# A change to a kernel

A Trainium2 kernel in raw Bass. Each change is traced through the code before it is run; then its result is given, and at the end why.

## The inputs

From the reference program:

~~~python
D_MODEL = 1024
BATCH = 1
SEQ = 512
DEPTH = 1
CHUNK = 64
N_HEADS = D_MODEL // 128
HEAD_DIM = 64
ATT_W = N_HEADS * HEAD_DIM
Q_BLOCK = 128
CONV_C = D_MODEL // 2
CONV_K = 31
PEER_HEADS = 8
PEER_DK = 128
PEER_DHALF = PEER_DK // 2
N_KEYS = 128
N_EXPERTS = N_KEYS * N_KEYS
PEER_TOPK = 16
PEER_BLOCK = 128
ALPHA = (2.0 * DEPTH) ** 0.25
BETA = (8.0 * DEPTH) ** -0.25
LN_EPS = 1e-5
SPLIT_SIZES = (ATT_W, ATT_W, ATT_W, N_HEADS, CONV_C, CONV_C, D_MODEL, D_MODEL)
IN_WIDTH = int(sum(SPLIT_SIZES))
kernel_name = "hybrid_fox_conformer_peer_block"
_drawn_inputs = setup_inputs
def setup_inputs(seed: int = 0) -> dict:
    key = jax.random.key(seed)
    ks = jax.random.split(key, 24)
    f32 = jnp.float32
    nrm = lambda k, shp: jax.random.normal(k, shp, f32)
    L, D = DEPTH, D_MODEL
    return {
        "x": nrm(ks[0], (BATCH, SEQ, D)),
        "c": nrm(ks[1], (BATCH, D)),
        "w_mod": nrm(ks[2], (L, D, 6 * D)) * (0.5 * D ** -0.5),
        "b_mod": nrm(ks[3], (L, 6 * D)) * 0.02,
        "w_in": nrm(ks[4], (L, D, IN_WIDTH)) * D ** -0.5,
        "b_f": jax.random.uniform(ks[5], (L, N_HEADS), f32, 1.0, 5.0),
        "conv_w": nrm(ks[6], (L, CONV_K, CONV_C)) * CONV_K ** -0.5,
        "conv_b": nrm(ks[7], (L, CONV_C)) * 0.02,
        "conv_ln_g": 1.0 + 0.02 * nrm(ks[8], (L, CONV_C)),
        "conv_ln_b": 0.02 * nrm(ks[9], (L, CONV_C)),
        "w_attn_out": nrm(ks[10], (L, ATT_W, D)) * (ATT_W ** -0.5 * BETA),
        "w_conv_out": nrm(ks[11], (L, CONV_C, D)) * (CONV_C ** -0.5 * BETA),
        "w_out": nrm(ks[12], (L, D, D)) * (D ** -0.5 * BETA),
        "ln1_g": 1.0 + 0.02 * nrm(ks[13], (L, D)),
        "ln1_b": 0.02 * nrm(ks[14], (L, D)),
        "peer_wq": nrm(ks[15], (L, D, PEER_HEADS * PEER_DK)) * D ** -0.5,
        "peer_sub_keys": nrm(ks[16], (L, 2, N_KEYS, PEER_DHALF)) * PEER_DHALF ** -0.5,
        "peer_u": nrm(ks[17], (L, N_EXPERTS, D)) * D ** -0.5,
        "peer_v": nrm(ks[18], (L, N_EXPERTS, D)) * BETA,
        "ln2_g": 1.0 + 0.02 * nrm(ks[19], (L, D)),
        "ln2_b": 0.02 * nrm(ks[20], (L, D)),
    }
def setup_inputs(seed=0):
    import zlib
    import numpy as np
    out = dict(_drawn_inputs(seed))
    spreads = {}
    factors = {'conv_b': 3.061, 'conv_ln_g': 3.967, 'conv_ln_b': 4.261, 'ln2_g': 2.835, 'ln2_b': 2.949}
    for name, (base, spread) in spreads.items():
        noise = np.random.default_rng([zlib.crc32(name.encode()), seed]).standard_normal(out[name].shape)
        drawn = base * np.exp(spread * noise) if base else spread * noise
        out[name] = __import__('jax').numpy.asarray(drawn.astype(out[name].dtype))
    for name, factor in factors.items():
        out[name] = (out[name] * factor).astype(out[name].dtype)
    return out
~~~

## The kernel

This version passes the check below. Parts that the changes do not touch are left out, as marked.

~~~python
from contextlib import ExitStack
import concourse.bass as bass
from concourse import mybir
F32 = mybir.dt.float32
F32R = mybir.dt.float32r
I32 = mybir.dt.int32
U32 = mybir.dt.uint32
ALU = mybir.AluOpType
ACT = mybir.ActivationFunctionType
AX = mybir.AxisListType.X
P = 128
D = 1024
T = 512
KD = D // P
TT = T // P
HEADS = 8
DH = 64
AW = HEADS * DH
AT = AW // P
CC = 512
CT = CC // P
TAPS = 31
PH = 8
NK = 128
TOPK = 16
HK = PH * TOPK
MODT = 6 * D // P
EPS = 1e-5
ALPHA = 2.0 ** 0.25
NEG = -3.0e38
HALF = D // 2
Q0, K0, F0, V0, C0, G0 = 0, 4, 8, 9, 13, 21
Y0, O0, W0, NBLK = 37, 45, 53, 61
RAW = 4
SPL = 3
STREAM = [("mod", m) for m in range(16)]
for _n in range(NBLK):
    STREAM.append(("w", _n))
    if G0 <= _n < G0 + 32:
        STREAM.append(("mod", _n - G0 + 16))
AT_STREAM = {e: s for s, e in enumerate(STREAM)}
RECTS = [(0, 1, 16), (1, 1, 8), (2, 2, 5), (4, 4, 3), (8, 8, 1)]
NCAND = sum(na * nb for _, na, nb in RECTS)
CH = NK
GR = 8
LEAD = 16
TB = 64
NTB = T // TB
TOK = 4
NBT = P // TOK
OH = 4
PRE_T, PRE_G, FILL = 12, 4, 8
PER = PRE_T + PRE_G
PRE = TT * PER + FILL
PS = 8
VR = 4
def build(nc, x, cb, b_modc, w_modt, wblk, b_fc, conv_wc, conv_vec, keys_t, u_t, v_tab, rows, out):
    with ExitStack() as ctx:
        KB = 1024
        base = (nc.sbuf_base + 31) // 32 * 32
        def sb(name, shape, dt, kb):
            return nc.alloc_sbuf_tensor_at(name, shape, dt, offset=base + int(kb * KB))
        def sem(name):
            return ctx.enter_context(nc.semaphore(name))
        bank = [ctx.enter_context(nc.psum_tensor(f"bank{i}", [P, 512], F32)) for i in range(8)]
        act_hi = sb("act_hi", [P, KD, T], F32R, 0)
        act_lo = sb("act_lo", [P, KD, T], F32R, 16)
        raw = sb("raw", [P, RAW, D], F32, 32)
        whi = sb("whi", [P, SPL, D], F32R, 48)
        wlo = sb("wlo", [P, SPL, D], F32R, 60)
        xres = sb("xres", [P, TT, D], F32, 72)
        prob = sb("prob", [P, 1280], F32, 72)
        probT = sb("probT", [P, TT, T], F32, 77)
        qa = sb("qa", [DH + 2, HEADS, T], F32, 88)
        ka = sb("ka", [DH + 2, HEADS, T], F32, 104)
# ... lines 76 to 82 left out
        hc = sb("hc", [P, CT, T + TAPS - 1], F32, 132)
# ... lines 84 to 86 left out
        xn = sb("xn", [P, TT, D], F32, 149)
        uraw = sb("uraw", [P, KD, T], F32, 165)
        attT = sb("attT", [P, AT, T], F32, 181)
        frow = sb("frow", [HEADS, 4, T], F32, 189)
        cs = sb("cs", [P, D], F32, 197)
# ... lines 92 to 108 left out
        one = [sb(f"one{i}", [P, 2, TOK, NK], F32, kb) for i, kb in enumerate((184, 188, 112, 116))]
# ... lines 110 to 116 left out
        def small(name, shape, dt):
            n = 4
            for s in shape[1:]:
                n *= s
            t = nc.alloc_sbuf_tensor_at(name, shape, dt, offset=base + cur[0])
            cur[0] += (n + 31) // 32 * 32
            return t
# ... lines 124 to 126 left out
        modc = small("modc", [P, MODT], F32)
# ... lines 128 to 131 left out
        stats = small("stats", [P, TT, 2, 6], F32)
        mv = small("mv", [P, TT, 2], F32)
        sq = small("sq", [P, 4, TT], F32)
        att_s = small("att_s", [P, 4, TT], F32)
        assert cur[0] <= nc.sbuf_usable_end - base, cur[0]
        mask = sb("mask", [P, T], F32, 85.5)
        keys = sb("keys", [P, 2 * NK], F32, 56)
        sv = sb("sv", [P, PH, 2, TOPK], F32, 57)
        si = sb("si", [P, PH, 2, TOPK], U32, 58)
        sif = sb("sif", [P, PH, 2, TOPK], F32, 59)
        cv = sb("cv", [P, PH, TOPK], F32, 68)
        pos = sb("pos", [P, PH, TOPK], U32, 68.5)
        posf = sb("posf", [P, PH, TOPK], F32, 69)
# ... lines 145 to 150 left out
        gates_dram = nc.dram_tensor("gates_by_key", [NTB, P, NK, TB], F32, kind="Internal").ap()
        gel_dram = nc.dram_tensor("gelu_ahead", [PRE // 4, P, 4, T], F32, kind="Internal").ap()
        x1_dram = nc.dram_tensor("x_after_first", [TT, P, D], F32, kind="Internal").ap()
        small_in = sem("small_in")
        x_in = sem("x_in")
        c_in = sem("c_in")
        raw_in = [sem(f"raw_in{i}") for i in range(RAW)]
        raw_free = sem("raw_free")
        blk_hi = sem("blk_hi")
        blk_lo = sem("blk_lo")
        blk_mm = sem("blk_mm")
# ... lines 162 to 164 left out
        const_r = sem("const_r")
        mask_r = sem("mask_r")
        cs_r = sem("cs_r")
        var_r = sem("var_r")
        dev_r = sem("dev_r")
        xn_r = sem("xn_r")
        xT_mm = sem("xT_mm")
        u_raw = sem("u_raw")
        a_hi = sem("a_hi")
        a_lo = sem("a_lo")
# ... lines 175 to 251 left out
            def __init__(self, eng, s):
                self.eng, self.s, self.n, self.turn = eng, s, 0, 0
            def link(self, ins):
                self.n += 1
                ins.then_inc(self.s, 1)
                self.eng.wait_ge(self.s, self.turn + self.n)
                if not isinstance(self.turn, int):
                    self.eng.sem_inc(alone, 1)
        def need(eng, s, value):
            if not isinstance(value, int) or value > 0:
                eng.wait_ge(s, value)
        TILES = list(range(V0)) + list(range(C0, Y0))
        z_bank = {n: (n % 2 if n < V0 else (n - C0) % 2 if n < G0 else (n - G0) % 3) for n in TILES}
        by_dve = [n for n in TILES if n == F0 or (C0 <= n < G0 and (n - C0) % 2 == 0)]
        by_act = [n for n in TILES if n not in by_dve]
        def z_wait(pe, n):
            last = [m for m in TILES if m < n and z_bank[m] == z_bank[n]]
            if last:
                m = last[-1]
                if m in by_dve:
                    pe.wait_ge(z_dve, by_dve.index(m) + 1)
                else:
                    pe.wait_ge(z_act, by_act.index(m) + 1)
        def tri(q):
            return P * q * (q + 1) // 2
        v_half = v_tab.rearrange("(c e) (h d) -> c h e d", e=P, h=2)
        x_pt = x.rearrange("(t p) d -> p t d", p=P)
        NG = CH // GR
        FIRST = (PRE // GR + 2) // 2 * 2
        block = ctx.enter_context(nc.Block())
        @block.sync
        def _(sp):
            sp.dma_start(xres[:], x_pt).then_inc(x_in, 16)
            sp.dma_start(cs[:], cb.broadcast_to([P, D])).then_inc(c_in, 16)
            for dst, src in ((bmod[:], b_modc), (bf[:], b_fc), (convw[:], conv_wc), (convv[:], conv_vec)):
                sp.dma_start(dst, src).then_inc(small_in, 16)
            def stream(s):
                kind, n = STREAM[s]
                if s >= RAW:
                    sp.wait_ge(raw_free, s - RAW + 1)
                sp.dma_start(raw[:, s % RAW, :], w_modt[n] if kind == "mod" else wblk[n]).then_inc(raw_in[s % RAW], 16)
            s_f, s_y = AT_STREAM[("w", C0 + 2)], AT_STREAM[("w", Y0 + 2)]
            for s in range(s_f):
                stream(s)
            sp.wait_ge(f_ready, 1)
            for h in range(HEADS):
                sp.dma_start(qa[DH:DH + 1, h, :], frow[h:h + 1, 0, :]).then_inc(aug_in, 16)
                sp.dma_start(ka[DH + 1:DH + 2, h, :], frow[h:h + 1, 1, :]).then_inc(aug_in, 16)
            for s in range(s_f, s_y):
                stream(s)
            sp.wait_ge(o_mm, HEADS)
            sp.dma_start(xres[:], x_pt).then_inc(x_again, 16)
            for i in range(2):
                sp.dma_start(rows1[:, 1 + i, :], rows[i:i + 1].broadcast_to([P, D])).then_inc(row_in, 16)
            for s in range(s_y, len(STREAM)):
                stream(s)
            sp.wait_ge(const_r, 2)
            for side in range(2):
                sp.dma_start(keys[side * DH:(side + 1) * DH, side * NK:(side + 1) * NK],
                             keys_t[side]).then_inc(small_in, 16)
            def load_u(c, slot):
                need(sp, u_lo, c - RAW + 1)
                src = u_t[c] if isinstance(c, int) else u_t[bass.ds(c, 1)].rearrange("o p d -> (o p) d")
                sp.dma_start(raw[:, slot, :], src).then_inc(u_in[slot], 16)
            def load_v(g, k, half):
                n, c = half * GR + k, GR * g + k
                need(sp, v_lo, 16 * g + n - VR + 1)
                src = v_half[c, half] if isinstance(c, int) else \
                    v_half[bass.ds(c, 1), half].rearrange("o e d -> (o e) d")
                sp.dma_start(vraw[:, n % VR, :], src).then_inc(v_in[n % VR], 16)
            sp.wait_ge(raw_free, len(STREAM))
            def store_gel(m, slot):
                sp.wait_ge(gel_out, 16 * m + 16)
                sp.wait_ge(gel_r, 4 * m + 4)
                dst = gel_dram[m] if isinstance(m, int) else \
                    gel_dram[bass.ds(m, 1)].rearrange("o p c t -> (o p) c t")
                sp.dma_start(dst, gelz[:, 4 * slot:4 * slot + 4, :]).then_inc(gel_out, 16)
            sp.sem_inc(gel_out, 16)
            for c in range(PRE_T):
# ... lines 331 to 347 left out
            def group(g, with_u):
                for k in range(GR):
                    if with_u:
                        load_u(GR * g + LEAD + k, k % RAW)
                    if not isinstance(g, int) or g > 0 or k >= VR:
                        load_v(g, k, 0)
                for k in range(GR):
                    load_v(g, k, 1)
# ... lines 356 to 365 left out
            for i in range(2):
                sp.dma_start(rows2[:, 1 + i, :], rows[2 + i:3 + i].broadcast_to([P, D])).then_inc(fin_in, 16)
            for t in range(TT):
                sp.wait_ge(y_r, t + 1)
# ... lines 370 to 372 left out
        def _(pool):
            ch = Chain(pool, pch)
            ch.link(nc.gpsimd.memset(ident[:], 0.0))
            ch.link(nc.gpsimd.affine_select(out=ident[:], in_=ident[:], compare_op=ALU.not_equal, fill=1.0,
                                            base=0, pattern=[[-1, P]], channel_multiplier=1))
            nc.gpsimd.iota(iota[:], pattern=[[1, NK]], base=0, channel_multiplier=0,
                           allow_small_or_imprecise_dtypes=True)
            nc.gpsimd.memset(consts[:], 1.0 / CC)
            nc.gpsimd.memset(hc[:, :, 0:TAPS - 1], 0.0).then_inc(const_r, 1)
            pool.wait_ge(xn_r, 1)
            ch.link(nc.gpsimd.memset(mask[:], 0.0))
            nc.gpsimd.affine_select(out=mask[:], in_=mask[:], compare_op=ALU.is_ge, fill=NEG,
                                    base=T - P, pattern=[[-1, T]], channel_multiplier=1).then_inc(mask_r, 1)
            i = CT - 1
            pool.wait_ge(small_in, 64)
            pool.wait_ge(hc_r, CT)
            pool.wait_ge(aug_in, 16 * 2 * HEADS)
            ch.link(nc.gpsimd.tensor_scalar(conv[:, i, :], hc[:, i, 0:T], convw[:, i, 0:1], convv[:, 0, i:i + 1],
                                            ALU.mult, ALU.add))
            for k in range(1, TAPS):
                ch.link(nc.gpsimd.tensor_scalar(ptmp[:], hc[:, i, k:k + T], convw[:, i, k:k + 1], None, ALU.mult))
                ch.link(nc.gpsimd.tensor_tensor(conv[:, i, :], conv[:, i, :], ptmp[:], ALU.add))
            pool.nop().then_inc(conv_p, 1)
            pool.wait_ge(x1_r, TT)
            pool.dma_start(x1_dram.rearrange("t p d -> p t d"), xres[:]).then_inc(x1_out, 16)
            pool.wait_ge(blk_mm, NBLK)
            nc.gpsimd.memset(keys[:], 0.0).then_inc(const_r, 1)
            def by_expert(t):
                for h in range(PH):
                    pool.wait_ge(eq_r, 8 * t + (h + 1))
                    nc.gpsimd.tensor_tensor(eq[:, h % 2], eq[:, h % 2],
                                            ecand[:, h, :].unsqueeze(1).broadcast_to([P, TOPK, NCAND]),
                                            ALU.mult).then_inc(eqm_r, 1)
            def by_gate(t):
                for b in range(NBT):
                    pool.wait_ge(one_r, NBT * t + (b + 1))
                    row = one[b % OH][:, 1]
                    nc.gpsimd.tensor_tensor(row, row,
                                            selT[:, 2, b * TOK:(b + 1) * TOK].unsqueeze(2).broadcast_to([P, TOK, NK]),
                                            ALU.mult).then_inc(onem_r, 1)
            by_expert(0)
            with pool.Fori(0, TT - 1) as it:
                by_expert(it + 1)
                by_gate(it)
            by_gate(TT - 1)
            for i in range(2):
                pool.wait_ge(stage_out[i], 16 * (NTB // 2 + 1))
            def load_g(pr, slot):
                need(pool, w_mul, 2 * pr - 2)
                src = gates_dram[:, :, bass.ds(2 * pr, 2), :].rearrange("b p i t -> p b i t")
                pool.dma_start(gring[:, slot], src).then_inc(g_in[slot], 16)
            for pr in range(PRE // 2):
                load_g(pr, pr % 2)
                pool.wait_ge(gel_out, 16 * (pr // 2 + 2))
                pool.dma_start(gback[:, pr % 4], gel_dram[pr // 2, :, 2 * (pr % 2):2 * (pr % 2) + 2, :]
                               ).then_inc(back_in[pr % 4], 16)
            with pool.Fori(PRE // 4, CH // 4) as it:
                load_g(2 * it, 0)
                load_g(2 * it + 1, 1)
        @block.scalar
        def _(act):
            ch = Chain(act, ach)
            def hi(n):
                s = AT_STREAM[("w", n)]
                act.wait_ge(raw_in[s % RAW], 16 * (s // RAW + 1))
                need(act, blk_mm, n - SPL + 1)
                nc.scalar.activation(whi[:, n % SPL, :], raw[:, s % RAW, :], ACT.Copy).then_inc(blk_hi, 1)
            def root(done):
                act.wait_ge(var_r, done)
                nc.scalar.activation(sq[:, 1, :], sq[:, 0, :], ACT.Sqrt).then_inc(dev_r, 1)
            def act_parts(first):
                for kd in range(KD):
                    act.wait_ge(u_raw, first + kd + 1)
                    nc.scalar.activation(act_hi[:, kd, :], uraw[:, kd, :], ACT.Copy).then_inc(a_hi, 1)
            act.wait_ge(c_in, 16)
            nc.scalar.activation(cs[:], cs[:], ACT.Silu).then_inc(cs_r, 1)
            root(1)
            act_parts(0)
            hi(0)
            hi(1)
            for n in range(G0):
                hi(n + 2)
                if n < F0:
                    act.wait_ge(blk_mm, n + 1)
                    dst = qa if n < K0 else ka
                    for r in range(2):
# ... lines 459 to 471 left out
                elif n >= C0 and (n - C0) % 2 == 1:
                    i = (n - C0) // 2
                    act.wait_ge(blk_mm, n + 1)
                    need(act, hc_r, i - 1)
                    nc.scalar.activation(sg[:, i % 2, :], bank[z_bank[n]][:, :], ACT.Sigmoid).then_inc(z_act, 1)
            def exp_tile(h, q):
                act.wait_ge(nmax, 4 * h + q + 1)
                w = P * (q + 1)
                nc.scalar.activation(prob[:, tri(q):tri(q) + w], bank[4 + q % 2][:, 0:w], ACT.Exp,
                                     bias=att_s[:, 1, q:q + 1], accum_out=att_s[:, 2, q:q + 1]).then_inc(p_exp, 1)
            def probs_T(h, q):
                act.wait_ge(pT_mm, 4 * h + q + 1)
                nc.scalar.activation(probT[:, 0:q + 1, q * P:(q + 1) * P],
                                     bank[6 + q % 2][:, 0:P * (q + 1)].rearrange("p (k c) -> p k c", c=P),
                                     ACT.Copy).then_inc(pT_sb, 1)
            def head_out(h):
                act.wait_ge(o_mm, h + 1)
                nc.scalar.activation(attT[(h % 2) * DH:(h % 2 + 1) * DH, h // 2, :], bank[3][0:DH, :],
                                     ACT.Copy).then_inc(o_sb, 1)
            def gate_tile(n):
                act.wait_ge(blk_mm, n + 1)
                m = (n - G0) % KD
                nc.scalar.activation((ga if n < G0 + KD else gb)[:, m, :], bank[z_bank[n]][:, :],
                                     ACT.Sigmoid).then_inc(z_act, 1)
# ... lines 496 to 537 left out
            for n in range(W0, NBLK):
                if n + 2 < NBLK:
                    hi(n + 2)
                act.wait_ge(blk_mm, n + 1)
                nc.scalar.activation(qT[:, n - W0, :], bank[(n - W0) % 2][:, :], ACT.Copy).then_inc(z_act, 1)
            def part_u(c, slot):
                act.wait_ge(u_in[slot % RAW], 16 * (c // RAW + 1) if isinstance(c, int) else 4 * c + 16 - 4 * (slot % RAW))
                need(act, u_mm, c - 1)
                nc.scalar.activation(whi[:, slot % 2, :], raw[:, slot % RAW, :], ACT.Copy).then_inc(u_hi, 1)
            def gelu(c, slot, buf=gel):
                act.wait_ge(u_mm, c + 1)
                if buf is gel:
                    act.wait_ge(w_mul, c - LEAD + 1)
                nc.scalar.activation(buf[:, slot, :], bank[slot % 2][:, :], ACT.Gelu_apprx_tanh).then_inc(gel_r, 1)
            def ahead(c, p, last=False):
                if not isinstance(c, int) or c:
                    if (p - 1) % 4 == 0:
                        act.wait_ge(gel_out, 4 * (c - 1) if not isinstance(c, int) else max(16, 4 * (c - 1)))
                    gelu(c - 1, (p - 1) % PS, gelz)
                if not last:
                    part_u(c + 1, (p + 1) % PS)
            def gates(t, b):
                s, t0 = b // (TB // TOK), b % (TB // TOK) * TOK
                if t0 == 0:
                    act.wait_ge(stage_out[s], 16 * t + 16)
                act.wait_ge(gt_mm, NBT * t + (b + 1 + OH))
                nc.scalar.activation(stage[:, s, :, t0:t0 + TOK].rearrange("p i t -> p t i"),
                                     bank[2 + b % 2][:, :].rearrange("p (t i) -> p t i", t=TOK),
                                     ACT.Copy).then_inc(gt_sb, 1)
                if t0 == TB - TOK:
                    act.wait_ge(gt_sb, NBT * t + (b + 1 + 2))
                    dst = gates_dram[2 * t + s] if isinstance(t, int) else \
                        gates_dram[bass.ds(2 * t + s, 1)].rearrange("o p i t -> (o p) i t")
                    act.dma_start(dst, stage[:, s]).then_inc(stage_out[s], 16)
            def selecting(t, c0, p0):
                for j in range(PRE_T):
                    ahead(c0 + j, p0 + j)
                    if j == 8:
                        act.wait_ge(gate_sub, t + 1)
                        nc.scalar.activation(sel[:, 1, :, :], cv[:], ACT.Exp).then_inc(gate_exp, 1)
            def laying(t, c0, p0):
                for b in range(NBT):
                    if b % 8 == 4:
                        ahead(c0 + b // 8, p0 + b // 8)
                    gates(t, b)
            act.sem_inc(gt_sb, 2)
            for i in range(2):
                act.sem_inc(stage_out[i], 16)
            part_u(0, 0)
# ... lines 587 to 591 left out
            def part_w(c, k):
                act.wait_ge(w_mul, c + 1)
                nc.scalar.activation(eh[:, k, :], wf[:, k % 2, :], ACT.Copy).then_inc(w_hi, 1)
            def part_v(g, n):
                act.wait_ge(v_in[n % VR], 16 * (4 * g + n // VR + 1))
                need(act, v_mm, 16 * g + n - VR + 1)
                nc.scalar.activation(vhi[:, n % VR, :], vraw[:, n % VR, :], ACT.Copy).then_inc(v_hi, 1)
# ... lines 599 to 637 left out
        def _(dve):
# ... lines 639 to 641 left out
            def until(n):
                while done[0] <= AT_STREAM[("w", n)]:
                    entry()
            def entry():
                s = done[0]
                kind, n = STREAM[s]
                dve.wait_ge(raw_in[s % RAW], 16 * (s // RAW + 1))
                if kind == "mod":
                    nc.vector.scalar_tensor_tensor(out=raw[:, s % RAW, :], in0=raw[:, s % RAW, :], scalar=1.0,
                                                   in1=cs[:], op0=ALU.mult, op1=ALU.mult,
                                                   accum_out=modc[:, n:n + 1]).then_inc(raw_free, 1)
                else:
                    dve.wait_ge(blk_hi, n + 1)
                    nc.vector.tensor_tensor(wlo[:, n % SPL, :], raw[:, s % RAW, :],
                                            whi[:, n % SPL, :].bitcast(F32), ALU.subtract).then_inc(raw_free, 1)
                done[0] += 1
            def norm(src, dst, roots):
                for t in range(TT):
                    for i in range(2):
                        last = nc.vector.bn_stats(stats[:, t, i, :], src[:, t, i * HALF:(i + 1) * HALF])
                link(last)
                for t in range(TT):
                    last = nc.vector.bn_aggr(mv[:, t, :], stats[:, t, :, :].rearrange("p a b -> p (a b)"))
                link(last)
                nc.vector.tensor_scalar(sq[:, 0, :], mv[:, :, 1], EPS, None, ALU.add).then_inc(var_r, 1)
                dve.wait_ge(dev_r, roots)
                link(nc.vector.reciprocal(sq[:, 2, :], sq[:, 1, :]))
                link(nc.vector.tensor_tensor(sq[:, 3, :], sq[:, 2, :], sq[:, 2, :], ALU.mult))
                link(nc.vector.tensor_tensor(sq[:, 3, :], sq[:, 3, :], sq[:, 0, :], ALU.mult))
                link(nc.vector.tensor_scalar(sq[:, 3, :], sq[:, 3, :], -0.5, 1.5, ALU.mult, ALU.add))
                link(nc.vector.tensor_tensor(sq[:, 2, :], sq[:, 2, :], sq[:, 3, :], ALU.mult))
                for t in range(TT):
                    last = nc.vector.tensor_scalar(dst[:, t, :], src[:, t, :], mv[:, t, 0:1], sq[:, 2, t:t + 1],
                                                   ALU.subtract, ALU.mult)
                return last
            def modulate(sh, sc, first):
                for kd in range(KD):
                    dve.wait_ge(xT_mm, first + kd + 1)
                    nc.vector.tensor_scalar(uraw[:, kd, :], bank[kd][:, :], modc[:, sc + kd:sc + kd + 1],
                                            modc[:, sh + kd:sh + kd + 1], ALU.mult, ALU.add).then_inc(u_raw, 1)
                for kd in range(KD):
                    dve.wait_ge(a_hi, first + (KD if first else 0) + kd + 1)
                    nc.vector.tensor_tensor(act_lo[:, kd, :], uraw[:, kd, :], act_hi[:, kd, :].bitcast(F32),
                                            ALU.subtract).then_inc(a_lo, 1)
            def bias(m, n, one):
                link(nc.vector.tensor_tensor(modc[:, m:m + n], modc[:, m:m + n], bmod[:, m:m + n], ALU.add))
                if one:
                    link(nc.vector.tensor_scalar(modc[:, m:m + n], modc[:, m:m + n], 1.0, None, ALU.add))
            nc.vector.memset(qa[DH:DH + 2, :, :], 1.0)
            link(nc.vector.memset(ka[DH:DH + 2, :, :], 1.0))
            dve.wait_ge(x_in, 16)
            norm(xres, xn, 1).then_inc(xn_r, 1)
            dve.wait_ge(cs_r, 1)
            for m in range(16):
                entry()
            dve.wait_ge(small_in, 64)
            dve.wait_ge(raw_free, 16)
            bias(0, 8, False)
            bias(8, 8, True)
            modulate(0, 8, 0)
            until(1)
            for n in range(G0):
                until(n + 2)
                if n == F0:
                    dve.wait_ge(blk_mm, n + 1)
                    nc.vector.tensor_scalar(frow[:, 2, :], bank[z_bank[n]][0:HEADS, :], bf[:, 0:1], None,
                                            ALU.add).then_inc(f_log, 1)
                    dve.wait_ge(f_log, 1)
                    nc.vector.memset(frow[:, 1, :], 1.0).then_inc(z_dve, 1)
                elif n == V0 + 2:
# ... lines 712 to 714 left out
                    link(nc.vector.tensor_tensor_scan(frow[:, 0, :], frow[:, 1, :], frow[:, 2, :], 0.0,
                                                      ALU.mult, ALU.add))
                    nc.vector.tensor_scalar(frow[:, 1, :], frow[:, 0, :], -1.0, None, ALU.mult).then_inc(f_ready, 1)
                elif n == C0 - 1:
                    dve.wait_ge(v_mm1, 1)
                    for t in range(2, 4):
                        nc.vector.tensor_copy(vals[:, t, :], bank[4 + t][:, :]).then_inc(v_dve, 1)
                elif n >= C0 and (n - C0) % 2 == 1:
                    i = (n - C0) // 2
                    dve.wait_ge(const_r, 1)
                    dve.wait_ge(z_act, by_act.index(n) + 1)
                    nc.vector.tensor_tensor(hc[:, i, TAPS - 1:], bank[z_bank[n - 1]][:, :], sg[:, i % 2, :],
# ... lines 727 to 729 left out
            def score_max(h, q):
                dve.wait_ge(s_mm, 4 * h + q + 1)
                w = P * (q + 1)
                link(nc.vector.tensor_tensor_reduce(out=bank[4 + q % 2][:, 0:w], in0=bank[4 + q % 2][:, 0:w],
                                                    in1=mask[:, T - w:T], scale=1.0, scalar=NEG,
                                                    op0=ALU.add, op1=ALU.max, accum_out=att_s[:, 0, q:q + 1]))
                nc.vector.tensor_scalar(att_s[:, 1, q:q + 1], att_s[:, 0, q:q + 1], -1.0, None,
                                        ALU.mult).then_inc(nmax, 1)
            def prob_norm(h, q):
                dve.wait_ge(p_exp, 4 * h + q + 1)
                w = P * (q + 1)
                link(nc.vector.reciprocal(att_s[:, 3, q:q + 1], att_s[:, 2, q:q + 1]))
                nc.vector.tensor_scalar(prob[:, tri(q):tri(q) + w], prob[:, tri(q):tri(q) + w], att_s[:, 3, q:q + 1],
                                        None, ALU.mult).then_inc(p_norm, 1)
            DC = CT - 1
            taps = [(k, i) for k in range(TAPS) for i in range(DC)]
            def tap(j):
                k, i = taps[j]
                if k == 0:
                    nc.vector.tensor_scalar(conv[:, i, :], hc[:, i, 0:T], convw[:, i, 0:1], convv[:, 0, i:i + 1],
                                            ALU.mult, ALU.add).then_inc(conv_d, 1)
                else:
                    dve.wait_ge(conv_d, j - DC + 1)
                    nc.vector.scalar_tensor_tensor(out=conv[:, i, :], in0=hc[:, i, k:k + T],
                                                   scalar=convw[:, i, k:k + 1], in1=conv[:, i, :],
                                                   op0=ALU.mult, op1=ALU.add).then_inc(conv_d, 1)
# ... lines 756 to 813 left out
            def diagonals(dst, m0):
                for m in range(KD):
                    last = nc.vector.tensor_scalar(dst[:, m, :], ident[:], modc[:, m0 + m:m0 + m + 1], None, ALU.mult)
                last.then_inc(g_dg, 1)
            def gate_row(dst, banks, n):
                dve.wait_ge(g_mm, n)
                for half in range(2):
                    last = nc.vector.tensor_scalar(dst[:, half * HALF:(half + 1) * HALF], bank[banks + half][:, :],
                                                   float(CC), 1.0, ALU.mult, ALU.add)
                last.then_inc(g_row, 1)
# ... lines 824 to 855 left out
            def low_u(c, slot):
                dve.wait_ge(u_hi, c + 1)
                nc.vector.tensor_tensor(wlo[:, slot % 2, :], raw[:, slot % RAW, :],
                                        whi[:, slot % 2, :].bitcast(F32), ALU.subtract).then_inc(u_lo, 1)
# ... lines 860 to 881 left out
            def select(t, c0, p0):
                split = [0]
                def ahead():
                    if split[0] < PRE_T:
                        split[0] += 1
                        low_u(c0 + split[0], (p0 + split[0]) % PS)
# ... lines 888 to 912 left out
                nc.vector.tensor_tensor(cv[:], cv[:], gsum[:, 1, :].unsqueeze(2).broadcast_to([P, PH, TOPK]),
                                        ALU.subtract).then_inc(gate_sub, 1)
                def compare(h):
                    shape = [P, TOPK, NCAND]
                    nc.vector.tensor_tensor(eq[:, h % 2], posf[:, h, :].unsqueeze(2).broadcast_to(shape),
                                            iota[:, 0:NCAND].unsqueeze(1).broadcast_to(shape),
                                            ALU.is_equal).then_inc(eq_r, 1)
# ... lines 920 to 936 left out
            def transposed(t):
                dve.wait_ge(selT_mm, t + 1)
                nc.vector.tensor_copy(selT[:, 2, :], bank[2][:, P:2 * P])
                link(nc.vector.tensor_copy(selI[:, 0, :], bank[2][:, 0:P]))
                link(nc.vector.tensor_scalar(selI[:, 1, :], selI[:, 0, :], NK - 1, None, ALU.bitwise_and))
                link(nc.vector.tensor_scalar(selI[:, 0, :], selI[:, 0, :], NK.bit_length() - 1, None,
                                             ALU.logical_shift_right))
                link(nc.vector.tensor_copy(selT[:, 0:2, :], selI[:]))
                nc.vector.nop().then_inc(selT_sb, 1)
            def one_hots(t, c0, p0):
                for b in range(NBT):
                    if b % 8 == 5:
                        low_u(c0 + (b // 8 + 1), (p0 + b // 8 + 1) % PS)
                    dve.wait_ge(gt_mm, NBT * t + (b + 1))
                    row = one[b % OH]
                    shape = [P, TOK, NK]
                    for r in range(2):
                        ins = nc.vector.tensor_tensor(
                            row[:, r], iota[:].unsqueeze(1).broadcast_to(shape),
                            selT[:, 1 - r, b * TOK:(b + 1) * TOK].unsqueeze(2).broadcast_to(shape), ALU.is_equal)
                    ins.then_inc(one_r, 1)
# ... lines 958 to 986 left out
            def low_w(g, k):
                dve.wait_ge(w_hi, GR * g + k + 1)
                nc.vector.tensor_tensor(el[:, k, :], wf[:, k % 2, :], eh[:, k, :].bitcast(F32),
                                        ALU.subtract).then_inc(w_lo, 1)
            def low_v(g, n):
                dve.wait_ge(v_hi, 16 * g + n + 1)
                nc.vector.tensor_tensor(vlo[:, n % VR, :], vraw[:, n % VR, :], vhi[:, n % VR, :].bitcast(F32),
                                        ALU.subtract).then_inc(v_lo, 1)
            def add(g, half, first):
                for t in range(TT):
                    dve.wait_ge(pv_mm, 8 * g + 4 * half + t + 1)
                    need(dve, pv_add, 8 * g + 4 * half + t - 7)
                    dst = acc[:, t, half * HALF:(half + 1) * HALF]
                    if first:
                        nc.vector.tensor_copy(dst, bank[2 + t][:, :]).then_inc(pv_add, 1)
                    else:
                        nc.vector.tensor_tensor(dst, dst, bank[2 + t][:, :], ALU.add).then_inc(pv_add, 1)
# ... lines 1004 to 1061 left out
            for t in range(TT):
                nc.vector.tensor_tensor(xfin[:, t, :], acc[:, t, :], rows2[:, 2, :], ALU.add).then_inc(y_r, 1)
        @block.tensor
        def _(pe):
            mm = nc.tensor.matmul
            def three(o, wh, wl, mh, ml, start, stop):
                mm(o, wh, mh, start=start, stop=False)
                mm(o, wh, ml, start=False, stop=False)
                return mm(o, wl, mh, start=False, stop=stop)
            def transposes(turn):
                pe.wait_ge(xn_r, turn)
                for kd in range(KD):
                    for t in range(TT):
                        last = nc.tensor.transpose(bank[kd][:, t * P:(t + 1) * P], xn[:, t, kd * P:(kd + 1) * P],
                                                   ident[:])
                    last.then_inc(xT_mm, 1)
            def low_ready(n):
                pe.wait_ge(raw_free, AT_STREAM[("w", n)] + 1)
            def tile(n, o):
                low_ready(n)
                for kd in range(KD):
                    w = slice(kd * P, (kd + 1) * P)
                    last = three(o, whi[:, n % SPL, w], wlo[:, n % SPL, w], act_hi[:, kd, :], act_lo[:, kd, :],
                                 kd == 0, kd == KD - 1)
                last.then_inc(blk_mm, 1)
            def rows_block(n, b, o0):
                low_ready(n)
                for kk in range(2):
                    kd = 2 * b + kk
                    w = slice(kk * HALF, (kk + 1) * HALF)
                    for t in range(TT):
                        c = slice(t * P, (t + 1) * P)
                        last = three(bank[o0 + t][:, :], act_hi[:, kd, c], act_lo[:, kd, c],
                                     whi[:, n % SPL, w], wlo[:, n % SPL, w], kd == 0, kd == KD - 1)
                last.then_inc(blk_mm, 1)
                return last
            pe.wait_ge(const_r, 1)
            transposes(1)
            pe.wait_ge(a_lo, KD)
            for n in range(G0):
                if V0 <= n < C0:
                    rows_block(n, n - V0, 4)
                    if n == C0 - 1:
                        pe.wait_ge(blk_mm, C0)
                        pe.nop().then_inc(v_mm1, 1)
                else:
                    z_wait(pe, n)
                    tile(n, bank[z_bank[n]][:, :])
            def scores(h, q):
                need(pe, p_exp, 4 * h + q - 1)
                w = P * (q + 1)
                mm(bank[4 + q % 2][:, 0:w], qa[:, h, q * P:(q + 1) * P], ka[:, h, 0:w],
                   start=True, stop=True).then_inc(s_mm, 1)
            def prob_T(h, q):
                pe.wait_ge(p_norm, 4 * h + q + 1)
                need(pe, pT_sb, 4 * h + q - 1)
                for k in range(q + 1):
                    last = nc.tensor.transpose(bank[6 + q % 2][:, k * P:(k + 1) * P],
                                               prob[:, tri(q) + k * P:tri(q) + (k + 1) * P], ident[:])
                last.then_inc(pT_mm, 1)
            def attend(h):
                pe.wait_ge(pT_sb, 4 * h + 4)
                need(pe, o_sb, h)
                for k in range(TT):
                    last = mm(bank[3][0:DH, k * P:T], vals[:, k, h * DH:(h + 1) * DH], probT[:, k, k * P:T],
                              start=(k == 0), stop=(k == TT - 1))
                last.then_inc(o_mm, 1)
# ... lines 1129 to 1161 left out
            for n in range(Y0, O0):
# ... lines 1163 to 1167 left out
                for r in range(2):
                    for k in range(AT):
                        w = slice((r * AT + k) * P, (r * AT + k + 1) * P)
                        last = three(bank[4 * (j % 2) + 2 * branch + r][:, :], whi[:, n % SPL, w], wlo[:, n % SPL, w],
                                     src_hi[:, k, :], src_lo[:, k, :], k == 0, k == AT - 1)
                last.then_inc(blk_mm, 1)
                pe.wait_ge(blk_mm, n + 1)
                pe.nop().then_inc(y_mm, 1)
            def gate_row(dg, banks, n):
                pe.wait_ge(g_dg, n)
                for half in range(2):
                    last = mm(bank[banks + half][:, :], consts[:],
                              dg[:, 4 * half:4 * half + 4, :].rearrange("p m c -> p (m c)"), start=True, stop=True)
                last.then_inc(g_mm, 1)
            pe.wait_ge(y_free, 4)
            gate_row(dg1, 6, 1)
            pe.wait_ge(g_row, 1)
            pe.wait_ge(a_lo, 2 * KD)
            for half in range(2):
                for b in range(4):
                    rows_block(O0 + 4 * half + b, b, 4 * half)
                pe.wait_ge(blk_mm, O0 + 4 * half + 4)
                pe.nop().then_inc(o1_mm, 1)
            transposes(2)
            pe.wait_ge(a_lo, 3 * KD)
            for h in range(PH):
                need(pe, z_act, len(by_act) + h - 1 if h > 1 else 0)
                tile(W0 + h, bank[h % 2][:, :])
            pe.wait_ge(small_in, 96)
            pe.wait_ge(z_act, len(by_act) + PH)
            def first_product(c, slot, kds=range(KD)):
                if kds[0] == 0:
                    pe.wait_ge(u_lo, c + 1)
                    need(pe, gel_r, c - 1)
                for kd in kds:
                    w = slice(kd * P, (kd + 1) * P)
                    last = three(bank[slot % 2][:, :], whi[:, slot % 2, w], wlo[:, slot % 2, w],
                                 act_hi[:, kd, :], act_lo[:, kd, :], kd == 0, kd == KD - 1)
                if kds[-1] == KD - 1:
                    last.then_inc(u_mm, 1)
            def retrieval_scores(t):
                need(pe, sc_read, t)
                for h in range(PH):
                    last = mm(bank[4 + h // 2][:, (h % 2) * 256:(h % 2 + 1) * 256], qT[:, h, t * P:(t + 1) * P],
                              keys[:], start=True, stop=True)
                last.then_inc(sc_mm, 1)
            def sel_T(t):
                pe.wait_ge(sel_r, t + 1)
                pe.wait_ge(gt_sb, NBT * t + 2)
                for r in range(2):
                    last = nc.tensor.transpose(bank[2][:, r * P:(r + 1) * P],
                                               sel[:, r, :, :].rearrange("p h k -> p (h k)"), ident[:])
                last.then_inc(selT_mm, 1)
            def token_gates(t, b):
                n = NBT * t + b
                pe.wait_ge(onem_r, n + 1)
                pe.wait_ge(gt_sb, n + 1)
                if b == 0:
                    pe.wait_ge(selT_sb, t + 1)
                row = one[b % OH]
                for j in range(TOK):
                    last = mm(bank[2 + b % 2][:, j * NK:(j + 1) * NK], row[:, 0, j, :], row[:, 1, j, :],
                              start=True, stop=True)
                last.then_inc(gt_mm, 1)
            def selecting(t, c0, p0):
                for j in range(PRE_T):
                    first_product(c0 + j, (p0 + j) % PS)
                    if j == PRE_T // 2 - 1 and t + 1 < TT:
                        retrieval_scores(t + 1)
            def laying(t, c0, p0):
                for b in range(NBT):
                    token_gates(t, b)
                    if b % 2 == 1:
                        first_product(c0 + b // 8, (p0 + b // 8) % PS, range(b % 8 - 1, b % 8 + 1))
# ... lines 1242 to 1270 left out
            def group(g, with_u, last=False):
                for k in range(GR):
                    if with_u:
                        first_product(GR * g + LEAD + k, k)
                    second_product(g, k, 0)
                if last:
                    gate_row(dg2, 0, 2)
                for k in range(GR):
                    second_product(g, k, 1)
# ... lines 1280 to 1286 left out
def kernel(**inputs):
# ... lines 1288 to 1292 left out
    def tiles(w):
        return w.reshape(KD, P, -1, P).transpose(2, 1, 0, 3).reshape(-1, P, D)
    def branch(w):
        return w.reshape(AT, P, 4, 2, P).transpose(2, 1, 3, 0, 4).reshape(4, P, D)
# ... lines 1297 to 1323 left out
    for name, arr in arrays.items():
        arr = np.ascontiguousarray(arr)
        feeds[f"in_{name}_dram"] = arr
        args.append(nc.dram_tensor(f"in_{name}_dram", arr.shape, _mybir.dt.from_np(arr.dtype), kind="ExternalInput").ap())
    args.append(nc.dram_tensor("out_0_dram", (T, D), F32, kind="ExternalOutput").ap())
# ... lines 1329 to 1332 left out
~~~

## The check

Each version is built for the chip and then run in the instruction-level simulator with its race detector on. The run must end, and the outputs must be finite and agree with the reference within bounds. A version can fail by a data race, a semaphore race, a deadlock, NaN or inf, wrong values, a read of memory that it has not written, or a refusal by the build. The simulator fills memory that was never written with NaN and refuses most reads of bytes that still belong to an earlier tile. The race detector takes semaphore waits and drains, with what follows from them, as order. Queue order serves between TensorE's matmuls and transposes, except in the row-tile case below; on another engine it does not order a compute instruction's write after an earlier compute instruction's read, whatever the distance. It also counts as data races, when nothing orders them, two engines on one PSUM bank and 32-partition quadrant, reads included; two matmuls from different row tiles of one tiling mode into one bank and quadrant; and two Pool instructions in which different Q7 cores both read or both write the same 16 partitions, the cores being counted from each operand's start partition. A wait on an engine's compute instruction covers its earlier compute instructions. Most reads of SBUF or PSUM bytes last written under another tensor's name are refused, padding included.

## Change 1, to the kernel above

~~~diff
--- before.py
+++ after.py
@@ -33,9 +33,10 @@
 Y0, O0, W0, NBLK = 37, 45, 53, 61
 RAW = 4
 SPL = 3
-STREAM = [("mod", m) for m in range(16)]
+STREAM = [("mod", m) for m in range(14)] + [("w", 0), ("mod", 14), ("mod", 15)]
 for _n in range(NBLK):
-    STREAM.append(("w", _n))
+    if _n:
+        STREAM.append(("w", _n))
     if G0 <= _n < G0 + 32:
         STREAM.append(("mod", _n - G0 + 16))
 AT_STREAM = {e: s for s, e in enumerate(STREAM)}
@@ -135,7 +136,7 @@
         att_s = small("att_s", [P, 4, TT], F32)
         assert cur[0] <= nc.sbuf_usable_end - base, cur[0]
         mask = sb("mask", [P, T], F32, 85.5)
-        keys = sb("keys", [P, 2 * NK], F32, 56)
+        keys = sb("keys", [P, 2 * NK], F32, 104)
         sv = sb("sv", [P, PH, 2, TOPK], F32, 57)
         si = sb("si", [P, PH, 2, TOPK], U32, 58)
         sif = sb("sif", [P, PH, 2, TOPK], F32, 59)
@@ -281,8 +282,10 @@
         block = ctx.enter_context(nc.Block())
         @block.sync
         def _(sp):
+            sp.dma_start(cs[:], cb.broadcast_to([P, D])).then_inc(c_in, 16)
+            for s in range(RAW):
+                sp.dma_start(raw[:, s, :], w_modt[s]).then_inc(raw_in[s], 16)
             sp.dma_start(xres[:], x_pt).then_inc(x_in, 16)
-            sp.dma_start(cs[:], cb.broadcast_to([P, D])).then_inc(c_in, 16)
             for dst, src in ((bmod[:], b_modc), (bf[:], b_fc), (convw[:], conv_wc), (convv[:], conv_vec)):
                 sp.dma_start(dst, src).then_inc(small_in, 16)
             def stream(s):
@@ -291,7 +294,7 @@
                     sp.wait_ge(raw_free, s - RAW + 1)
                 sp.dma_start(raw[:, s % RAW, :], w_modt[n] if kind == "mod" else wblk[n]).then_inc(raw_in[s % RAW], 16)
             s_f, s_y = AT_STREAM[("w", C0 + 2)], AT_STREAM[("w", Y0 + 2)]
-            for s in range(s_f):
+            for s in range(RAW, s_f):
                 stream(s)
             sp.wait_ge(f_ready, 1)
             for h in range(HEADS):
@@ -378,7 +381,9 @@
             nc.gpsimd.iota(iota[:], pattern=[[1, NK]], base=0, channel_multiplier=0,
                            allow_small_or_imprecise_dtypes=True)
             nc.gpsimd.memset(consts[:], 1.0 / CC)
-            nc.gpsimd.memset(hc[:, :, 0:TAPS - 1], 0.0).then_inc(const_r, 1)
+            nc.gpsimd.memset(hc[:, :, 0:TAPS - 1], 0.0)
+            nc.gpsimd.memset(qa[DH:DH + 2, :, :], 1.0)
+            nc.gpsimd.memset(ka[DH:DH + 2, :, :], 1.0).then_inc(const_r, 1)
             pool.wait_ge(xn_r, 1)
             ch.link(nc.gpsimd.memset(mask[:], 0.0))
             nc.gpsimd.affine_select(out=mask[:], in_=mask[:], compare_op=ALU.is_ge, fill=NEG,
@@ -393,10 +398,10 @@
                 ch.link(nc.gpsimd.tensor_scalar(ptmp[:], hc[:, i, k:k + T], convw[:, i, k:k + 1], None, ALU.mult))
                 ch.link(nc.gpsimd.tensor_tensor(conv[:, i, :], conv[:, i, :], ptmp[:], ALU.add))
             pool.nop().then_inc(conv_p, 1)
+            pool.wait_ge(blk_mm, O0)
+            nc.gpsimd.memset(keys[:], 0.0).then_inc(const_r, 1)
             pool.wait_ge(x1_r, TT)
             pool.dma_start(x1_dram.rearrange("t p d -> p t d"), xres[:]).then_inc(x1_out, 16)
-            pool.wait_ge(blk_mm, NBLK)
-            nc.gpsimd.memset(keys[:], 0.0).then_inc(const_r, 1)
             def by_expert(t):
                 for h in range(PH):
                     pool.wait_ge(eq_r, 8 * t + (h + 1))
@@ -447,8 +452,8 @@
             act.wait_ge(c_in, 16)
             nc.scalar.activation(cs[:], cs[:], ACT.Silu).then_inc(cs_r, 1)
             root(1)
+            hi(0)
             act_parts(0)
-            hi(0)
             hi(1)
             for n in range(G0):
                 hi(n + 2)
@@ -577,7 +582,7 @@
                         nc.scalar.activation(sel[:, 1, :, :], cv[:], ACT.Exp).then_inc(gate_exp, 1)
             def laying(t, c0, p0):
                 for b in range(NBT):
-                    if b % 8 == 4:
+                    if b % 8 == 1:
                         ahead(c0 + b // 8, p0 + b // 8)
                     gates(t, b)
             act.sem_inc(gt_sb, 2)
@@ -655,15 +660,19 @@
                     nc.vector.tensor_tensor(wlo[:, n % SPL, :], raw[:, s % RAW, :],
                                             whi[:, n % SPL, :].bitcast(F32), ALU.subtract).then_inc(raw_free, 1)
                 done[0] += 1
-            def norm(src, dst, roots):
+            def norm(src, dst, roots, between=lambda: None):
                 for t in range(TT):
                     for i in range(2):
                         last = nc.vector.bn_stats(stats[:, t, i, :], src[:, t, i * HALF:(i + 1) * HALF])
+                    if t < TT - 1:
+                        between()
                 link(last)
+                between()
                 for t in range(TT):
                     last = nc.vector.bn_aggr(mv[:, t, :], stats[:, t, :, :].rearrange("p a b -> p (a b)"))
                 link(last)
                 nc.vector.tensor_scalar(sq[:, 0, :], mv[:, :, 1], EPS, None, ALU.add).then_inc(var_r, 1)
+                between()
                 dve.wait_ge(dev_r, roots)
                 link(nc.vector.reciprocal(sq[:, 2, :], sq[:, 1, :]))
                 link(nc.vector.tensor_tensor(sq[:, 3, :], sq[:, 2, :], sq[:, 2, :], ALU.mult))
@@ -673,29 +682,32 @@
                 for t in range(TT):
                     last = nc.vector.tensor_scalar(dst[:, t, :], src[:, t, :], mv[:, t, 0:1], sq[:, 2, t:t + 1],
                                                    ALU.subtract, ALU.mult)
+                    if t < TT - 1:
+                        between()
                 return last
             def modulate(sh, sc, first):
-                for kd in range(KD):
-                    dve.wait_ge(xT_mm, first + kd + 1)
-                    nc.vector.tensor_scalar(uraw[:, kd, :], bank[kd][:, :], modc[:, sc + kd:sc + kd + 1],
-                                            modc[:, sh + kd:sh + kd + 1], ALU.mult, ALU.add).then_inc(u_raw, 1)
-                for kd in range(KD):
-                    dve.wait_ge(a_hi, first + (KD if first else 0) + kd + 1)
-                    nc.vector.tensor_tensor(act_lo[:, kd, :], uraw[:, kd, :], act_hi[:, kd, :].bitcast(F32),
-                                            ALU.subtract).then_inc(a_lo, 1)
+                for kd in range(KD + 2):
+                    if kd < KD:
+                        dve.wait_ge(xT_mm, first + kd + 1)
+                        nc.vector.tensor_scalar(uraw[:, kd, :], bank[kd][:, :], modc[:, sc + kd:sc + kd + 1],
+                                                modc[:, sh + kd:sh + kd + 1], ALU.mult, ALU.add).then_inc(u_raw, 1)
+                    if kd > 1:
+                        dve.wait_ge(a_hi, first + (KD if first else 0) + kd - 1)
+                        nc.vector.tensor_tensor(act_lo[:, kd - 2, :], uraw[:, kd - 2, :],
+                                                act_hi[:, kd - 2, :].bitcast(F32), ALU.subtract).then_inc(a_lo, 1)
             def bias(m, n, one):
                 link(nc.vector.tensor_tensor(modc[:, m:m + n], modc[:, m:m + n], bmod[:, m:m + n], ALU.add))
                 if one:
                     link(nc.vector.tensor_scalar(modc[:, m:m + n], modc[:, m:m + n], 1.0, None, ALU.add))
-            nc.vector.memset(qa[DH:DH + 2, :, :], 1.0)
-            link(nc.vector.memset(ka[DH:DH + 2, :, :], 1.0))
+            dve.wait_ge(cs_r, 1)
+            for m in range(RAW):
+                entry()
             dve.wait_ge(x_in, 16)
-            norm(xres, xn, 1).then_inc(xn_r, 1)
-            dve.wait_ge(cs_r, 1)
-            for m in range(16):
+            norm(xres, xn, 1, entry).then_inc(xn_r, 1)
+            while done[0] <= AT_STREAM[("mod", 15)]:
                 entry()
             dve.wait_ge(small_in, 64)
-            dve.wait_ge(raw_free, 16)
+            dve.wait_ge(raw_free, AT_STREAM[("mod", 15)] + 1)
             bias(0, 8, False)
             bias(8, 8, True)
             modulate(0, 8, 0)
@@ -945,7 +957,7 @@
                 nc.vector.nop().then_inc(selT_sb, 1)
             def one_hots(t, c0, p0):
                 for b in range(NBT):
-                    if b % 8 == 5:
+                    if b % 8 == 6:
                         low_u(c0 + (b // 8 + 1), (p0 + b // 8 + 1) % PS)
                     dve.wait_ge(gt_mm, NBT * t + (b + 1))
                     row = one[b % OH]
@@ -1077,9 +1089,11 @@
                     last.then_inc(xT_mm, 1)
             def low_ready(n):
                 pe.wait_ge(raw_free, AT_STREAM[("w", n)] + 1)
-            def tile(n, o):
+            def tile(n, o, parts=None):
                 low_ready(n)
                 for kd in range(KD):
+                    if parts is not None:
+                        pe.wait_ge(a_lo, parts + kd + 1)
                     w = slice(kd * P, (kd + 1) * P)
                     last = three(o, whi[:, n % SPL, w], wlo[:, n % SPL, w], act_hi[:, kd, :], act_lo[:, kd, :],
                                  kd == 0, kd == KD - 1)
@@ -1097,7 +1111,6 @@
                 return last
             pe.wait_ge(const_r, 1)
             transposes(1)
-            pe.wait_ge(a_lo, KD)
             for n in range(G0):
                 if V0 <= n < C0:
                     rows_block(n, n - V0, 4)
@@ -1106,7 +1119,11 @@
                         pe.nop().then_inc(v_mm1, 1)
                 else:
                     z_wait(pe, n)
-                    tile(n, bank[z_bank[n]][:, :])
+                    if n == 0:
+                        pe.wait_ge(u_raw, 1)
+                    if n == 1:
+                        pe.wait_ge(u_raw, 2)
+                    tile(n, bank[z_bank[n]][:, :], 0 if n == 0 else None)
             def scores(h, q):
                 need(pe, p_exp, 4 * h + q - 1)
                 w = P * (q + 1)
@@ -1189,10 +1206,11 @@
                 pe.wait_ge(blk_mm, O0 + 4 * half + 4)
                 pe.nop().then_inc(o1_mm, 1)
             transposes(2)
-            pe.wait_ge(a_lo, 3 * KD)
             for h in range(PH):
                 need(pe, z_act, len(by_act) + h - 1 if h > 1 else 0)
-                tile(W0 + h, bank[h % 2][:, :])
+                if h < 2:
+                    pe.wait_ge(u_raw, KD + h + 1)
+                tile(W0 + h, bank[h % 2][:, :], 2 * KD if h == 0 else None)
             pe.wait_ge(small_in, 96)
             pe.wait_ge(z_act, len(by_act) + PH)
             def first_product(c, slot, kds=range(KD)):
~~~

### Trace

1. The diff, hunk by hunk.
- `STREAM`: `("w", 0)` moves to s=14, mod 14 and 15 to s=15 and 16; later indices stay (w1 at 17).
- `keys` moves from 56 KiB to 104 KiB, the offset of `ka`.
- SP: `cs` and `raw` slots 0..3 load before `xres`; `stream` starts at s=4.
- Pool: gains the `qa[64:66]` and `ka[64:66]` memsets; `const_r` now rides on the `ka` one.
- Pool: the `keys` memset waits `blk_mm >= O0` (45) instead of 61 and precedes `x1_r`.
- ACT: `hi(0)` before `act_parts(0)`; `ahead` at `b % 8 == 1`.
- DVE: `norm` gains `between`; `modulate` interleaves; the `qa`/`ka` memsets and their `link` leave; `low_u` at `b % 8 == 6`.
- PE: `tile` waits `a_lo` per `kd`; the block waits on `a_lo` go; `u_raw` waits guard banks 0 and 1.

2. Stream counts. SP loads `w_modt[0..3]` into slots 0..3, matching `STREAM[0..3]`, each `raw_in[s] += 16`. DVE waits `cs_r >= 1`, runs entries 0..3, then `x_in`. `between` fires 3 + 1 + 1 + 3 = 8 times: entries 4..11. The `while` runs 12..16. `stream(4)` needs `raw_free >= 1`, given by entry 0, and the `xres` load is issued ahead of it. The wait before `bias` is `raw_free >= 17`, which covers the accumulator writes of mod 0..15 into `modc`.

3. Can entry 14 deadlock on `blk_hi >= 1`? ACT runs Silu, `root(1)`, `hi(0)`. `root(1)` needs `var_r >= 1`, raised after entry 7. `hi(0)` needs `raw_in[2] >= 16 * (14 // 4 + 1) = 64`, from `stream(14)`, which needs `raw_free >= 11` (entry 10). All precede entry 14 on DVE. `act_parts(0)` needs `u_raw`, raised after entry 16, so `hi(0)` had to come first, and it does. No cycle.

4. `norm` with `between`. `entry` touches `raw`, `cs`, `modc`, `whi`, `wlo`, none of `stats`, `mv`, `sq`, `xn`. `last` is local to `norm`, so `link(last)` still follows the last `bn_stats`, and `xn_r` rides on the t=3 write, covering t=0..2.

5. The Pool memsets as initialisers. SP later writes `qa[64:65]` and `ka[65:66]` after `f_ready >= 1`. Is that ordered after the memsets? PE waits `const_r >= 1` before its first transpose; DVE waits `blk_mm >= 9` at `n == F0` and raises `f_ready` afterwards. The chain holds, and `scores` on PE sits behind the same `const_r` wait. The removed `link` guarded only those two DVE memsets.

6. The Pool memsets against their neighbours on Pool. The sequence after the last `ch.link` is:
`nc.gpsimd.iota(iota[:], ...)`, `memset(consts[:], 1.0 / CC)`, `memset(hc[:, :, 0:TAPS - 1], 0.0)`, `memset(qa[DH:DH + 2, :, :], 1.0)`, `memset(ka[DH:DH + 2, :, :], 1.0).then_inc(const_r, 1)`.
No wait or drain stands between any two of them. `hc` is `[P, CT, ...]` and starts at partition 0, so partitions 64..79 are written by core 64 // 16 = 4. `qa[64:66]` starts at partition 64; counted from its start partition, partitions 64 and 65 fall to core 0. Two different cores then write the group 64..79 in two Pool instructions. Does program order separate them? The Trainium skill, "GPSIMD Engine Reference", states that consecutive Pool instructions are no barrier between Q7 cores: a core starts the next instruction when its own share is done. The check counts exactly this pair as a data race, by 16-partition group and not by bytes. Nothing orders `hc` and `qa`. The `qa` and `ka` memsets both use core 0 and do not conflict with each other.

7. The same question after the pair. Next come `pool.wait_ge(xn_r, 1)` and `memset(mask[:], 0.0)`, where core 4 again writes 64..79. `xn_r` follows `cs_r`, `x_in`, `raw_in`, `dev_r` and DVE's own links; none of these follows `const_r`, since DVE waits on it only at `n >= C0`. So the `ka` memset and the `mask` memset form a second unordered pair of the same kind.

8. `keys` at 104 KiB spans 1 KiB over `ka`. `ka` is last read by `scores`, before block 37 on PE, so `blk_mm >= 45` covers it. The `keys` DMAs wait `const_r >= 2`, and PE reads after `small_in >= 96`; every byte is written under the name `keys`. The second `const_r` increment follows `blk_mm >= 45`, behind PE's wait for 1; DVE's wait for 1 precedes `hc_r`, which Pool awaits earlier. Other tenants of 104..105 KiB would be declared in left-out lines 76 to 108; not judged.

9. `modulate`. Trip kd=0,1: only `uraw`. kd=2: `uraw[2]`, then `a_hi >= 1` for `act_lo[0]`. kd=9: `a_hi >= 8`, `act_lo[7]`. With `first = 8`: `a_hi >= 17..24`, the old values. ACT's part 0 needs only `u_raw >= first + 1`, already raised. The first `act_lo` write follows `xT_mm >= first + 3`, which covers PE's earlier reads of `act_lo`.

10. PE banks. Tile 0 writes bank 0 after `u_raw >= 1`, the DVE read of bank 0, and reads part `kd` after `a_lo >= kd + 1`, which implies `a_hi`. DVE meanwhile reads banks 3..7 only. At kd=7 the wait is `a_lo >= 8`, the removed wait, so tile 1 and `rows_block` on banks 4..7 are covered. For `W0`: `a_lo >= 17..24`; `a_lo >= 17` already follows the reads of banks 0..2, and 24 equals the old `3 * KD`.

11. `laying`. At b=1 of a block, `ahead(c)` waits `u_mm >= c`, raised at b=7 of the previous block; that `token_gates` needs `gt_sb` from `gates` two steps back, already issued. `part_u(c + 1)` writes the `whi` slot of chunk c−1 after `u_mm >= c`; the gelu reads the bank PE is not writing. `low_u(c + 1)` at b=6 waits `u_hi >= c + 2`, raised at b=1, and is needed by PE at b=9. DVE reaches b=6 after token gate 1 or so, given the `OH` offset seen in `gates`. The SP order of `load_u` and `store_gel` is left out.

12. Weighing. The reordered stream, `modulate` and PE waits close on printed lines. The Pool memsets starting at partition 64 sit with no wait beside full-height Pool writes, at the very start of the run and on every schedule. The unseen neighbours of `keys` would matter only much later. The expected first failure is the data race between Q7 cores at the `hc` and `qa` memsets.

Verdict before the run: it fails with a data race (chance of passing: 7 in 100).

### Result

The version failed with a data race.

~~~text
RaceCondition: Serialization hazard (Pool instruction with Q7 core 4 writing SBUF partitions 64-79 then Pool instruction with Q7 core 0 writing SBUF partitions 64-79): the earlier instruction is Pool instruction #10 and engine Pool is only synchronized with Pool instructions through #7 when the current instruction issues; two Q7 cores both reading, or both writing, the same 16 SBUF partitions at the same time can corrupt data and hang the Pool engine (seen on trn2 hardware). Make the Pool engine wait for the earlier instruction's completion before it issues the current one.
Earlier instruction:
I-1545 :  PL Memset out=[dt.float32@hc_66_set:[[2168, 128], [542, 4], [1, 30]]] mode=Const constant=0 
Current instruction:
I-1546 :  PL Memset out=[dt.float32@qa_57_set+262144:[[4096, 2], [1, 4096]]] mode=Const constant=1065353216 
~~~

## Trying a fix

Steps 6 and 7 hold. Pool instruction #10 is the `hc` memset, core 4 on partitions 64-79; the current one is the `qa` memset, core 0; Pool is synchronized only through #7. The repair needs a wait between them and another between the `ka` and `mask` memsets.

~~~diff
--- before.py
+++ after.py
@@ -382,7 +382,8 @@
                            allow_small_or_imprecise_dtypes=True)
             nc.gpsimd.memset(consts[:], 1.0 / CC)
-            nc.gpsimd.memset(hc[:, :, 0:TAPS - 1], 0.0)
+            ch.link(nc.gpsimd.memset(hc[:, :, 0:TAPS - 1], 0.0))
             nc.gpsimd.memset(qa[DH:DH + 2, :, :], 1.0)
             nc.gpsimd.memset(ka[DH:DH + 2, :, :], 1.0).then_inc(const_r, 1)
+            pool.wait_ge(const_r, 1)
             pool.wait_ge(xn_r, 1)
             ch.link(nc.gpsimd.memset(mask[:], 0.0))
~~~

The link completes `hc`, and with it `iota` and `consts`, before core 0 starts on `qa`. The wait for `const_r` completes `ka` before `mask`; the second increment comes later on Pool, so it cannot disturb that wait. `Chain` counts the extra link itself, and no cycle arises. The main risk is a hidden fault: `keys` at 104 KiB may share bytes with a tensor declared in left-out lines, and the shifted `ahead` also meets left-out code. Chance of passing: 70 in 100.

The patched version passed the check.

The run confirms that both waits together satisfy the check and close no cycle; the patched version was not run on a chip. They cure the fault by real completion order and keep the memsets on Pool. Given up is the overlap of the `hc` and `qa` memsets, and of `ka` with what follows. Neither wait was tested alone. The risks that the forecast placed in left-out lines did not show.

## Why change 1 failed

The rule comes from the check and its message: two Q7 cores may not both read, or both write, the same 16 partitions unordered, the cores being counted from each operand's start partition. The Trainium skill, "GPSIMD Engine Reference", states that consecutive Pool instructions are no barrier between cores. The message reports corruption and hangs on trn2; the failing version was run only in the simulator. Before the change the `qa` and `ka` memsets ran on VectorE, and the `hc` memset's printed neighbours on Pool took the same cores for the same partitions.

The trace in hindsight. Step 6 decided it, naming the memsets and the cores as the message does. Step 7's pair, `ka` against `mask`, never showed as a failure of its own, since the run stopped at the first pair; the patched version puts a wait there too. Step 8 left the tenants of 104..105 KiB to left-out lines 76 to 108, which is too narrow, since lines 110 to 116 and 145 to 150 are left out as well and could declare some. It also placed the last `scores` before block 37, though the calls are not printed and would stand in left-out lines 1129 to 1161. Step 11 took the first `gt_mm` offset from `gates` and left the `load_u` order unseen; step 5 leaned on partly left-out lines before `f_ready`. The patched version keeps all of these unchanged and passes, which settles them for the simulator only.

To carry over. When an instruction with an operand that starts at a partition other than 0 moves onto Pool, compare it with the Pool instructions before and after it. Where different cores, counted from each operand's start partition, both read or both write the same 16 partitions, look for a completion wait between the two instructions.
